# A change to a kernel

A Trainium2 kernel in raw Bass for eight cores. Each change is traced through the code before it is run; then its result is given, and at the end why.

## The inputs

From the reference program:

~~~python
D_MODEL = 2048
BATCH = 8
SEQ = 2048
DEPTH = 1
HEAD_DIM = 64
N_Q_HEADS = D_MODEL // HEAD_DIM
N_KV_HEADS = 4
GQA_GROUP = N_Q_HEADS // N_KV_HEADS
WINDOW = 128
GLA_HEADS = 4
GLA_DK = (D_MODEL // 2) // GLA_HEADS
GLA_DV = D_MODEL // GLA_HEADS
GLA_GATE_RANK = 16
GLA_GATE_NORMALIZER = 16.0
GLA_CHUNK = 64
FFN_HIDDEN = ((8 * D_MODEL // 3 + 255) // 256) * 256
RMS_EPS = 1e-6
MASK_VALUE = -1e30
IN_WIDTHS = (
    N_Q_HEADS * HEAD_DIM,
    N_KV_HEADS * HEAD_DIM,
    N_KV_HEADS * HEAD_DIM,
    GLA_HEADS * GLA_DK,
    GLA_HEADS * GLA_DK,
    GLA_HEADS * GLA_DV,
    GLA_GATE_RANK,
    GLA_HEADS * GLA_DV,
    D_MODEL,
    D_MODEL,
)
D_IN = sum(IN_WIDTHS)
kernel_name = "hybrid_swa_sink_gla_swiglu_block"
def setup_inputs(seed: int = 0) -> dict:
    key = jax.random.key(seed)
    ks = jax.random.split(key, 14)
    f32 = jnp.float32
    def normal(k, shape, scale):
        return jax.random.normal(k, shape, f32) * scale
    return {
        "x": jax.random.normal(ks[0], (BATCH, SEQ, D_MODEL), f32),
        "norm1_w": 1.0 + normal(ks[1], (DEPTH, D_MODEL), 0.02),
        "w_in": normal(ks[2], (DEPTH, D_MODEL, D_IN), D_MODEL ** -0.5),
        "gla_gate_w2": normal(ks[3], (DEPTH, GLA_GATE_RANK, GLA_HEADS * GLA_DK), GLA_GATE_RANK ** -0.5),
        "gla_gate_b": normal(ks[4], (DEPTH, GLA_HEADS * GLA_DK), 0.02),
        "attn_sinks": normal(ks[5], (DEPTH, N_Q_HEADS), 0.5),
        "gla_norm_w": 1.0 + normal(ks[6], (DEPTH, GLA_DV), 0.02),
        "w_out": normal(ks[7], (DEPTH, D_MODEL, D_MODEL), D_MODEL ** -0.5),
        "norm2_w": 1.0 + normal(ks[8], (DEPTH, D_MODEL), 0.02),
        "w_ffn_gate": normal(ks[9], (DEPTH, D_MODEL, FFN_HIDDEN), D_MODEL ** -0.5),
        "w_ffn_up": normal(ks[10], (DEPTH, D_MODEL, FFN_HIDDEN), D_MODEL ** -0.5),
        "w_ffn_down": normal(ks[11], (DEPTH, FFN_HIDDEN, D_MODEL), FFN_HIDDEN ** -0.5),
        "final_norm_w": 1.0 + normal(ks[12], (D_MODEL,), 0.02),
    }
~~~

## The kernel

This version passes the check below. Parts that the changes do not touch are left out, as marked.

~~~python
import numpy as np
import concourse.bass as bass
import concourse.mybir as mybir
from collections import deque
from concourse.bass_utils import run_bass_kernel_spmd
F32 = mybir.dt.float32
BF16 = mybir.dt.bfloat16
AF = mybir.ActivationFunctionType
ALU = mybir.AluOpType
D = 2048
T = 2048
HT = 1024
NTL = HT // 128
KC = D // 128
FF = 5632
HC = FF // 128
DIN = 12816
O_AQ, O_AK, O_AV, O_GQ, O_GK, O_GV, O_GLR, O_GR, O_GA, O_GB = (
    0, 2048, 2304, 2560, 3584, 4608, 6656, 6672, 8720, 10768)
EPS = 1e-6
NEG = -30000.0
KB = 1024
CELL = 256
RING = 4
PIECES = (15, 15, 14)
ENGS = ("pe", "act", "dve", "pool", "sp")
class Op:
    __slots__ = ("eng", "fn", "deps", "chan", "inc", "signal", "count", "is_dma", "seq")
class Sched:
    def __init__(self, nc):
        self.nc = nc
        self.streams = {e: [] for e in ENGS}
        self.last_w = {}
        self.readers = {}
        self.chan_ops = {}
        self.final_waits = []
    def op(self, eng, fn, reads=(), writes=(), dma=False, chan=None):
        o = Op()
        o.eng = eng
        o.fn = fn
        o.is_dma = dma
        o.inc = 16 if dma else 1
        o.chan = ("dma", chan) if dma else eng
        o.signal = bool(dma)
        o.count = None
        best = {}
        def add(d):
            if (not d.is_dma) and (not dma) and d.eng == eng and eng == "pe":
                return
            b = best.get(d.chan)
            if b is None or d.seq > b.seq:
                best[d.chan] = d
        for r in reads:
            w = self.last_w.get(r)
            if w is not None:
                add(w)
            if isinstance(r, tuple) and r[0] == "ps":
                for rd in self.readers.get(r, {}).values():
                    if rd.eng != eng:
                        add(rd)
        for r in writes:
            w = self.last_w.get(r)
            if w is not None:
                add(w)
            for rd in self.readers.get(r, {}).values():
                add(rd)
        o.deps = list(best.values())
        lst = self.chan_ops.setdefault(o.chan, [])
        o.seq = len(lst)
        lst.append(o)
        wset = set(writes)
        for r in wset:
            self.last_w[r] = o
            self.readers[r] = {}
        for r in reads:
            if r not in wset:
                self.readers.setdefault(r, {})[o.chan] = o
        self.streams[eng].append(o)
        return o
    def finalize_on(self, eng, ops):
        self.final_waits.append((eng, list(ops)))
    def emit(self):
# ... lines 83 to 92 left out
        for chan, ops in self.chan_ops.items():
# ... lines 94 to 100 left out
            if any_sig:
                sems[chan] = nc.alloc_semaphore(name="sm%d" % nsem)
# ... lines 103 to 132 left out
class Buf:
    def __init__(self, nc, name, base, off, shape, dt):
# ... lines 135 to 142 left out
        flat = nc.alloc_sbuf_tensor_at(name, [128, n], dt, offset=base + off)[:, :]
        self.flat = flat
# ... lines 145 to 150 left out
        self.end = off + n * self.es
    def k(self, r0=0, r1=None, c0=0, c1=None):
        r1 = self.rows if r1 is None else r1
        c1 = self.w if c1 is None else c1
        out = []
        for r in range(r0, r1):
            b0 = self.off + (r * self.w + c0) * self.es
            b1 = self.off + (r * self.w + c1) * self.es
            out.extend(range(b0 // CELL, (b1 + CELL - 1) // CELL))
        return out
    def f(self, c0, c1):
        b0 = self.off + c0 * self.es
        b1 = self.off + c1 * self.es
        return list(range(b0 // CELL, (b1 + CELL - 1) // CELL))
    @property
    def all(self):
        return self.f(0, self.n)
def build_nc():
    nc = bass.Bass("TRN2", target_bir_lowering=False)
    S = Sched(nc)
    def din(name, shape):
        return nc.dram_tensor(name, list(shape), F32, kind="ExternalInput").ap()
# ... lines 173 to 187 left out
    out = nc.dram_tensor("out", [T, D], F32, kind="ExternalOutput").ap()
    hd = nc.dram_tensor("hd", [T, D], F32, kind="Internal").ap()
    w2d = nc.dram_tensor("w2d", [96, 1024], BF16, kind="Internal").ap()
    sd = nc.dram_tensor("sd", [4, 128, 1024], F32, kind="Internal").ap()
# ... lines 192 to 196 left out
    TOTAL = 212736
# ... lines 198 to 200 left out
    def alloc(name, shape, dt, at=None):
        seen[name] = seen.get(name, 0) + 1
        nm = "%s%d" % (name, seen[name])
        if at is None:
            at = cur[0]
            b = Buf(nc, nm, base, at, shape, dt)
            cur[0] = (b.end + CELL - 1) // CELL * CELL
        else:
            b = Buf(nc, nm, base, at, shape, dt)
        assert b.end <= TOTAL, (shape, at, b.end)
        return b
# ... lines 212 to 214 left out
    pconst = alloc("pconst", [2], F32, at=512)
# ... lines 216 to 219 left out
    ssb = alloc("ssb", [64], F32)
    kprev = alloc("kprev", [4, 128], BF16)
    vprev = alloc("vprev", [4, 64], BF16)
# ... lines 223 to 226 left out
    X = alloc("X", [KC, HT], BF16)
    mT = alloc("mT", [KC, HT], BF16)
    M0 = cur[0]
    MSZ = TOTAL - M0
# ... lines 231 to 237 left out
    vT = alloc("vT", [NTL, 256], BF16, at=c + 8 * KB)
# ... lines 239 to 248 left out
    Sst = [alloc("Sst", [2, 512], F32, at=c + 4 * KB * j) for j in range(2)]
# ... lines 250 to 256 left out
    g_attm = [alloc("g_attm", [128], BF16, at=c + 31 * KB + 256 * j) for j in range(2)]
    g_sc = [alloc("g_sc", [3, 2, 8], F32, at=M0 + 75 * KB + 256 * j) for j in range(2)]
    qd = alloc("qd", [2, HT], BF16, at=M0 + 40 * KB)
    ki = alloc("ki", [2, HT], BF16, at=M0 + 44 * KB)
    eg = alloc("eg", [2, 512], F32, at=M0 + 48 * KB)
    ei = alloc("ei", [2, 512], F32, at=M0 + 52 * KB)
    gm_ = alloc("gm_", [2, 512], F32, at=M0 + 56 * KB)
    gl_ = alloc("gl_", [2, 512], F32, at=M0 + 60 * KB)
    w2S = alloc("w2S", [HT], BF16, at=M0 + 64 * KB)
    glrS = alloc("glrS", [HT], BF16, at=M0 + 66 * KB)
    gst = [alloc("gst", [96], BF16, at=M0 + 68 * KB + 256 * j) for j in range(2)]
    gr = [alloc("gr", [2, 64], F32, at=M0 + 69 * KB + 512 * j) for j in range(2)]
    wt = [alloc("wt", [HT], F32, at=M0 + 48 * KB + 4 * KB * j) for j in range(2)]
    wp = [alloc("wp", [HT], BF16, at=M0 + 56 * KB + 2 * KB * j) for j in range(3)]
    gnws = alloc("gnws", [512], F32, at=M0 + 72 * KB)
    scanm = alloc("scanm", [512], BF16, at=M0 + 74 * KB)
    hboff = [48, 52, 32, 36, 40, 44, 24, 28]
    hb = [alloc("hb", [D], BF16, at=M0 + o_ * KB) for o_ in hboff]
    hsl = [alloc("hsl", [512], F32, at=W0 + 3 * KB + 2 * KB * j) for j in range(4)]
    hw = [alloc("hw", [512], F32, at=W0 + 3 * KB + 2 * KB * j) for j in range(8)]
    silu = [alloc("silu", [512], BF16, at=W0 + KB * j) for j in range(3)]
    xnr = [alloc("xnr", [D], BF16, at=W0 + 11 * KB + 4 * KB * j) for j in range(2)]
    n2b = alloc("n2b", [D], F32, at=M0)
    fnw_sb = alloc("fnw_sb", [D], F32, at=W0 + 11 * KB)
    xn0 = [alloc("xn0", [D], BF16, at=M0 + 4 * KB * j) for j in range(9)]
    ps = [nc.alloc_psum_tensor("ps%d" % i, [128, 512], F32) for i in range(3)]
    psS = nc.alloc_psum_tensor("psS", [128, 4, 512], F32)
    ps += [psS[:, i, :] for i in range(4)]
    ps.append(nc.alloc_psum_tensor("ps7", [128, 512], F32))
    pools = {"m": [0, 1, 2], "s": [3, 4, 5, 6, 7]}
    pix = {"m": 0, "s": 0}
    def bank(p):
        lst = pools[p]
        b = lst[pix[p] % len(lst)]
        pix[p] += 1
        return b
    def trview(b):
        return ps[b][:, 0:256].bitcast(BF16).rearrange("p (a b) -> p a b", a=4)
    stc = [0]
    def scol():
        j = stc[0] % 64
        stc[0] += 1
        return stat.ap[:, j:j + 1], [("st", j)]
    wlist = []
    WQ = {"issued": 0, "used": 0}
    def wkeys(slot, part, nparts):
        return [("w", slot, q) for q in range(4) if q % nparts == part]
    def issue_load():
        i = WQ["issued"]
        if i >= len(wlist):
            return
        slot = i % RING
        parts = wlist[i]
        for p, (dst_fn, src) in enumerate(parts):
            S.op("pool", (lambda e, dst_fn=dst_fn, src=src, slot=slot: e.dma_start(out=dst_fn(wsl[slot].ap), in_=src)),
                 writes=wkeys(slot, p, len(parts)), dma=True, chan=("w", slot, p))
        WQ["issued"] = i + 1
    def take():
        i = WQ["used"]
        WQ["used"] = i + 1
        return i % RING
    def full(w_, src, c0, n=512):
        return [((lambda d, n=n: d[:, :, 0:n]), src[:, :, c0:c0 + n])]
    def wres(slot):
        return [("w", slot, q) for q in range(4)]
    def mm(mms, reads, writes):
        def fn(e):
            ins = None
            for (o_, l_, r_, s0, s1) in mms:
                ins = e.matmul(o_, lhsT=l_, rhs=r_, start=s0, stop=s1)
            return ins
        return S.op("pe", fn, reads=reads, writes=writes)
    def act(out_ap, in_ap, func, reads, writes, **kw):
        S.op("act", lambda e: e.activation(out=out_ap, in_=in_ap, func=func, **kw), reads=reads, writes=writes)
    def tt(eng, out_ap, a, b, op, reads, writes):
        S.op(eng, lambda e: e.tensor_tensor(out=out_ap, in0=a, in1=b, op=op), reads=reads, writes=writes)
    def stt(out_ap, a, sc, b, op0, op1, reads, writes):
        S.op("dve", lambda e: e.scalar_tensor_tensor(out=out_ap, in0=a, scalar=sc, in1=b, op0=op0, op1=op1),
             reads=reads, writes=writes)
    def ts(eng, out_ap, a, s1, s2, op0, op1, reads, writes):
        if s2 is None:
            S.op(eng, lambda e: e.tensor_scalar(out=out_ap, in0=a, scalar1=s1, scalar2=None, op0=op0), reads=reads,
                 writes=writes)
        else:
            S.op(eng, lambda e: e.tensor_scalar(out=out_ap, in0=a, scalar1=s1, scalar2=s2, op0=op0, op1=op1),
                 reads=reads, writes=writes)
    def copy(eng, out_ap, in_ap, reads, writes):
        if eng == "act":
            S.op("act", lambda e: e.copy(out=out_ap, in_=in_ap), reads=reads, writes=writes)
        else:
            S.op(eng, lambda e: e.tensor_copy(out=out_ap, in_=in_ap), reads=reads, writes=writes)
    def memset(eng, ap, v, writes):
        S.op(eng, lambda e: e.memset(ap, v), writes=writes)
    def spdma(out_ap, in_ap, reads, writes, chan):
        return S.op("sp", lambda e: e.dma_start(out=out_ap, in_=in_ap), reads=reads, writes=writes, dma=True, chan=chan)
    def rstd_pool(ss_ap, ss_k, n, f=1.0):
        t_ap, t_k = scol()
        ts("pool", t_ap, ss_ap, f / n, f * EPS, ALU.mult, ALU.add, ss_k, t_k)
        r_ap, r_k = scol()
        tt("pool", r_ap, t_ap, pconst.ap[:, 0:1], ALU.pow, t_k + ["pconst"], r_k)
        return r_ap, r_k
    chain_q = deque()
    side_q = deque()
    def step(q):
        while q:
            try:
                next(q[0])
                return
            except StopIteration:
                q.popleft()
    par = []
    def tick():
        step(chain_q)
        step(side_q)
        for gen in list(par):
            try:
                next(gen)
            except StopIteration:
                par.remove(gen)
    def drain_par():
        while par:
            for gen in list(par):
                try:
                    next(gen)
                except StopIteration:
                    par.remove(gen)
    def spaced(gen):
        for _ in gen:
            yield
            yield
    def sleep(n):
        for _ in range(n):
            yield
    def drain(q):
        while q:
            for _ in q.popleft():
                pass
    cst_tmp = alloc("cst_tmp", [4, 128], F32, at=W0)
    S.op("sp", lambda e: e.dma_start(out=nw.ap, in_=n1), writes=["nw"], dma=True, chan="c0")
    S.op("sp", lambda e: e.dma_start(out=cst_tmp.ap, in_=cst), writes=cst_tmp.all, dma=True, chan="c2")
    S.op("sp", lambda e: e.dma_start(out=sink.ap, in_=sink_l), writes=["sink"], dma=True, chan="c3")
    copy("dve", identb.ap, cst_tmp.ap[:, 0, :], cst_tmp.all, ["identb"])
    copy("dve", tri.ap, cst_tmp.ap[:, 1, :], cst_tmp.all, ["tri"])
    copy("dve", trip.ap, cst_tmp.ap[:, 2, :], cst_tmp.all, ["trip"])
    copy("dve", triq.ap, cst_tmp.ap[:, 3, :], cst_tmp.all, ["triq"])
    memset("dve", pconst.ap[:, 0:1], -0.5, ["pconst"])
    S.op("sp", lambda e: e.dma_start(out=gbias.ap, in_=gb_d), writes=["gbias"], dma=True, chan="c4")
    S.op("sp", lambda e: e.dma_start(out=w2m.ap, in_=w2m_d), writes=["w2m"], dma=True, chan="c5")
    for half in range(2):
        wlist.append([((lambda d: d[:, :, 0:256]), w_in_v[:, :, O_AV:O_AV + 256]),
                      ((lambda d: d[:, :, 256:272]), w_in_v[:, :, O_GLR:O_GLR + 16])])
        wlist.append(full(0, w_in_v, O_AK, 256))
        for kvh in range(4):
            wlist.append(full(0, w_in_v, O_AQ + kvh * 512))
            wlist.append(full(0, w_in_v, O_GA + kvh * 512))
        for h in range(4):
            wlist.append([((lambda d: d[:, :, 0:256]), w_in_v[:, :, O_GQ + h * 256:O_GQ + (h + 1) * 256]),
# ... lines 414 to 427 left out
    def xk(t):
        return X.k(0, KC, t * 128, (t + 1) * 128)
    XTB = [sum([xk(t) for t in range(tb * 4, tb * 4 + 4)], []) for tb in range(2)]
# ... lines 431 to 434 left out
            def tr(e, q=q, tv=tv):
                ins = None
                for j in range(4):
                    k = q * 4 + j
                    ins = e.transpose(out=tv[:, j, :], in_=src[:, k * 128:(k + 1) * 128], identity=identb.ap)
                return ins
# ... lines 441 to 444 left out
    def xbar(src, src_k, t):
        S.op("sp", lambda e: e.dma_start_transpose(out=X.ap[:, :, t * 128:(t + 1) * 128], in_=src), reads=src_k,
             writes=xk(t), dma=True, chan=("xb", t))
    def norm1_load(half, t, buf):
        r0 = half * HT + t * 128
        S.op("pool", lambda e: e.dma_start(out=buf.ap, in_=x[r0:r0 + 128, :]), writes=buf.all, dma=True,
             chan=("xn", buf.off))
    def norm1_tile(half, t, buf):
        ss, ssk = scol()
        S.op("act", lambda e: e.activation(out=X.ap[:, :, t * 128:(t + 1) * 128],
                                           in_=buf.ap.rearrange("p (a b) -> p a b", a=KC), func=AF.Square,
                                           accum_out=ss), reads=buf.all, writes=xk(t) + ssk)
        r, rk = rstd_pool(ss, ssk, D)
        yield
        ts("dve", buf.ap, buf.ap, r, None, ALU.mult, None, buf.all + rk, buf.all)
        yield
        transposes(buf.ap, buf.all, t)
        yield
    def grp_feat(slot, c0, m, tb, evac):
        b = bank("m")
        mm([(ps[b][0:m, :], wsl[slot].ap[:, k, c0:c0 + m], X.ap[:, k, tb * 512:(tb + 1) * 512], k == 0, k == KC - 1)
            for k in range(KC)], wres(slot) + XTB[tb], [("ps", b)])
        evac(b)
    def grp_tok(slot, c0, n, t, evac):
        b = bank("m")
        mm([(ps[b][:, 0:n], X.ap[:, k, t * 128:(t + 1) * 128], wsl[slot].ap[:, k, c0:c0 + n], k == 0, k == KC - 1)
            for k in range(KC)], wres(slot) + xk(t), [("ps", b)])
        evac(b)
    def glr_tr(t):
        yield
        b = bank("s")
        st_ = gst[t % 2]
        S.op("pe", lambda e: e.transpose(out=trview(b)[0:96, 0, :], in_=st_.ap, identity=identb.ap),
             reads=st_.all + ["identb"], writes=[("ps", b)])
        copy("act", glrS.ap[0:96, t * 128:(t + 1) * 128], trview(b)[0:96, 0, :], [("ps", b)],
             glrS.f(t * 128, (t + 1) * 128))
        yield
    def w2_split():
        w = [q.ap[0:96, :] for q in wt]
        p = [q.ap[0:96, :] for q in wp]
        spdma(w[0], w2r, [], wt[0].all, "w2r")
        yield
        yield
        copy("dve", p[0], w[0], wt[0].all, wp[0].all)
        tt("dve", w[1], w[0], p[0], ALU.subtract, wt[0].all + wp[0].all, wt[1].all)
        yield
        copy("dve", p[1], w[1], wt[1].all, wp[1].all)
        tt("dve", w[0], w[1], p[1], ALU.subtract, wt[1].all + wp[1].all, wt[0].all)
        yield
        copy("dve", p[2], w[0], wt[0].all, wp[2].all)
        o = w2S.ap[0:96, :]
        ts("dve", o, p[0], w2m.ap[0:96, 0:1], None, ALU.mult, None, wp[0].all + ["w2m"], w2S.all)
        yield
        for j in (1, 2):
            stt(o, p[j], w2m.ap[0:96, j:j + 1], o, ALU.mult, ALU.add, wp[j].all + ["w2m"] + w2S.all, w2S.all)
        spdma(w2d, o, w2S.all, ["w2d"], "w2d")
        yield
    def kv_stage(half, tb, vslot, slot):
        for t in range(tb * 4, tb * 4 + 4):
            def evv(b, t=t):
                copy("act", vT.ap[:, t, :], ps[b][:, 0:256], [("ps", b)], vT.k(t, t + 1))
                st_, r_ = gst[t % 2], gr[t % 2]
                z = ps[b][:, 256:272]
                copy("dve", st_.ap[:, 0:48].rearrange("p (a b) -> p a b", a=3),
                     z.unsqueeze(1).to_broadcast([128, 3, 16]), [("ps", b)], st_.all)
                tt("dve", r_.ap[:, 0, 0:16], z, st_.ap[:, 0:16], ALU.subtract, [("ps", b)] + st_.all, r_.all)
                copy("dve", st_.ap[:, 48:80].rearrange("p (a b) -> p a b", a=2),
                     r_.ap[:, 0, 0:16].unsqueeze(1).to_broadcast([128, 2, 16]), r_.all, st_.all)
                tt("dve", r_.ap[:, 1, 0:16], r_.ap[:, 0, 0:16], st_.ap[:, 48:64], ALU.subtract, r_.all + st_.all,
                   r_.all)
                copy("dve", st_.ap[:, 80:96], r_.ap[:, 1, 0:16], r_.all, st_.all)
                par.append(glr_tr(t))
            grp_tok(vslot, 0, 272, t, evv)
            tick()
        for kp in range(2):
            def evk(b, kp=kp):
                for a in range(2):
                    for dst in range(2):
                        kk = kp * 2 + a
                        copy("act" if dst else "dve",
                             kT[kk].ap[dst * 64:dst * 64 + 64, tb * 512:(tb + 1) * 512],
                             ps[b][a * 64:a * 64 + 64, :], [("ps", b)], kT[kk].f(tb * 512, (tb + 1) * 512))
            grp_feat(slot, kp * 128, 128, tb, evk)
            tick()
    def proj_unit(u, slots):
        kvh, tb = u
        st_ = (kvh * 2 + tb) % 2
        aq, asg = a_q[st_], a_sg[st_]
        for pr in range(4):
            def evq(b, pr=pr):
                copy("act", aq.ap[:, pr, :], ps[b][:, :], [("ps", b)], aq.k(pr, pr + 1))
            grp_feat(slots[0], pr * 128, 128, tb, evq)
            if pr == 3 and tb == 1:
                issue_load()
            tick()
        for pr in range(4):
            def evg(b, pr=pr):
                tmp = a_tmp[pr % 2]
                act(tmp.ap, ps[b][:, :], AF.Tanh, [("ps", b)], tmp.all, scale=0.5)
                ts("pool", asg.ap[:, pr, :], tmp.ap, 0.5, 0.5, ALU.mult, ALU.add, tmp.all, asg.k(pr, pr + 1))
            grp_feat(slots[1], pr * 128, 128, tb, evg)
            if pr == 3 and tb == 1:
                issue_load()
            tick()
    def vap(kvh, gblk):
        if gblk < 0:
            return vprev.ap[:, kvh, :], vprev.all
        return vT.ap[:, gblk, kvh * 64:(kvh + 1) * 64], vT.k(gblk, gblk + 1)
    SB = [("ps", 3 + i) for i in range(4)]
    sview = psS[:, :, :].rearrange("p b (c k) -> p (b c) k", c=2)
    def att_blocks(half):
        blocks = [(kvh, tb, n) for kvh in range(4) for tb in range(2) for n in range(4)]
        def scores(i):
            kvh, tb, n = blocks[i]
# ... lines 559 to 596 left out
        def exps(i):
            sm, sd_ = a_sm[i % 4], a_sd[i % 4]
            P = a_P[i % 2]
            for h in range(8):
                act(P.ap[:, h, :], a_sel.ap[:, h, :], AF.Exp, a_sel.k(h, h + 1) + sm.all, P.k(h, h + 1), scale=0.125,
                    bias=sm.ap[:, 1, h:h + 1])
            act(sd_.ap[:, 1, :], sd_.ap[:, 0, :], AF.Exp, sd_.all, sd_.all)
        def sums(i):
            sd_, P = a_sd[i % 4], a_P[i % 2]
            S.op("dve", lambda e: e.tensor_reduce(out=sd_.ap[:, 2, :], in_=P.ap, axis=mybir.AxisListType.X,
                                                  op=ALU.add), reads=P.all, writes=sd_.all)
            tt("dve", sd_.ap[:, 3, :], sd_.ap[:, 2, :], sd_.ap[:, 1, :], ALU.add, sd_.all, sd_.all)
            S.op("dve", lambda e: e.reciprocal(out=sd_.ap[:, 4, :], in_=sd_.ap[:, 3, :]), reads=sd_.all,
                 writes=sd_.all)
            tt("pool", P.ap, P.ap, sd_.ap[:, 4, :].unsqueeze(2).to_broadcast([128, 8, 128]), ALU.mult, P.all + sd_.all,
               P.all)
        tp = ps[7][:, :].bitcast(BF16).rearrange("p (a b) -> p a b", a=8)
        def trans(i):
            kvh, tb, n = blocks[i]
            P = a_P[i % 2]
            def tr(e):
                ins = None
                for h in range(8):
                    ins = e.transpose(out=tp[:, h, :], in_=P.ap[:, h, :], identity=identb.ap)
                return ins
# ... lines 622 to 644 left out
        N = len(blocks)
# ... lines 646 to 658 left out
    gbank = ["s"]
# ... lines 660 to 670 left out
        act(gl_.flat, gl_.flat, AF.Exp, gl_.all, gl_.all, scale=-1.0)
        act(gl_.flat, gl_.flat, AF.Ln, gl_.all, gl_.all, bias=1.0)
# ... lines 673 to 684 left out
    def gates_fin(h, tb):
        sc = g_sc[h % 2]
        act(eg.flat, gm_.flat, AF.Exp, gm_.all, eg.all, scale=1.0 / 16)
        act(ei.flat, gm_.flat, AF.Exp, gm_.all, ei.all, scale=-1.0 / 16)
        for j, (src, col) in enumerate(((gl_, 127), (gm_, 127), (gl_, 63))):
            v = src.flat.rearrange("p (a b c) -> p a b c", a=2, b=4)[:, :, :, col]
            act(sc.ap[:, j, :, tb * 4:(tb + 1) * 4], v, AF.Exp, src.all, [("gsc", h % 2, j, tb)], scale=1.0 / 16)
    def gates_side(h):
        for _ in gates_pre(h, 0):
            yield
        gates_fin(h, 0)
        yield
        for _ in gates_pre(h, 1):
            yield
    def s_init(half, h):
        st_ = Sst[h % 2]
        if half == 0:
            memset("pool", st_.flat, 0.0, st_.all)
        else:
            spdma(st_.flat, sd[h], [("sd", h)], st_.all, ("sl", h % 2))
    def chain_pair(half, h, t0):
        st_, sb_ = Sst[h % 2], Sbf[h % 2]
# ... lines 707 to 727 left out
            def tr(e):
                ins = None
                for dk in range(2):
                    ins = e.transpose(out=tv[:, dk, :], in_=ki.ap[:, dk, cs], identity=identb.ap)
                return ins
# ... lines 733 to 735 left out
        def c2(t):
# ... lines 737 to 748 left out
            G = g_G[t % 2]
# ... lines 750 to 763 left out
        def c3(t):
            G = g_G[t % 2]
            b = bank("s")
            tv = trview(b)
            def tr(e):
                ins = None
                for j in range(4):
                    ins = e.transpose(out=tv[:, j, :], in_=G.ap[:, j * 128:(j + 1) * 128], identity=identb.ap)
                return ins
            S.op("pe", tr, reads=G.all + ["identb"], writes=[("ps", b)])
            mk_ = mT.k(h * 4, h * 4 + 4, t * 128, (t + 1) * 128)
            mv = mT.ap[:, h * 4:(h + 1) * 4, t * 128:(t + 1) * 128]
            tt("dve", mv, tv, mv, ALU.add, [("ps", b)] + mk_, mk_)
# ... lines 777 to 782 left out
        yield
        c2(b_)
        yield
        c3(a)
        yield
        c3(b_)
        if t0 == NTL - 2 and half == 0:
            spdma(sd[h], st_.flat, st_.all, [("sd", h)], ("ss", h % 2))
        yield
    def gla_head(half, h):
        slot = take()
        for tb in range(2):
            for dk in range(2):
                def evq(b, dk=dk, tb=tb):
                    stt(qd.ap[:, dk, tb * 512:(tb + 1) * 512], ps[b][:, :], 1.0 / 16, eg.ap[:, dk, :], ALU.mult,
                        ALU.mult, [("ps", b)] + eg.k(dk, dk + 1), qd.k(dk, dk + 1, tb * 512, (tb + 1) * 512))
                grp_feat(slot, dk * 128, 128, tb, evq)
                tick()
            for dk in range(2):
                def evk(b, dk=dk, tb=tb):
                    tt("dve", ki.ap[:, dk, tb * 512:(tb + 1) * 512], ps[b][:, :], ei.ap[:, dk, :], ALU.mult,
                       [("ps", b)] + ei.k(dk, dk + 1), ki.k(dk, dk + 1, tb * 512, (tb + 1) * 512))
                grp_feat(slot, 256 + dk * 128, 128, tb, evk)
                if tb == 1 and dk == 1:
                    issue_load()
                tick()
            if tb == 0:
                gates_fin(h, 1)
        drain(chain_q)
        gbank[0] = "s"
        if h == 0 and half == 0:
            copy("pool", vprev.ap, vT.ap[:, NTL - 1, :].rearrange("p (a b) -> p a b", a=4), vT.k(NTL - 1, NTL),
                 vprev.all)
        if h + 1 < 4:
            side_q.append(gates_side(h + 1))
        s_init(half, h)
        sv, sr, sb2 = take(), take(), take()
        for p in range(4):
            if p > 0:
                chain_q.append(chain_pair(half, h, 2 * p - 2))
            for t in (2 * p, 2 * p + 1):
                def evv(b, t=t):
                    copy("act", g_v[t % 4].ap, ps[b][:, :], [("ps", b)], g_v[t % 4].all)
                grp_tok(sv, 0, 512, t, evv)
                if t == NTL - 1:
                    issue_load()
                tick()
            for t in (2 * p, 2 * p + 1):
                def evr(b, t=t):
                    tmp = g_tmp[t % 2]
                    rs = g_rs[t % 4]
                    act(tmp.ap, ps[b][:, :], AF.Tanh, [("ps", b)], tmp.all, scale=0.5)
                    stt(rs.ap, tmp.ap, 1.0, ps[b][:, :], ALU.add, ALU.mult, tmp.all + [("ps", b)], rs.all)
                grp_tok(sr, 0, 512, t, evr)
                if t == NTL - 1:
                    issue_load()
                tick()
            for t in (2 * p, 2 * p + 1):
                def evb(b, t=t):
                    tmp = g_tmp[t % 2]
                    rs = g_rs[t % 4]
                    act(tmp.ap, ps[b][:, :], AF.Tanh, [("ps", b)], tmp.all, scale=0.5)
                    stt(rs.ap, tmp.ap, 1.0, rs.ap, ALU.add, ALU.mult, tmp.all + rs.all, rs.all)
                    tt("pool", rs.ap, rs.ap, gnws.ap, ALU.mult, rs.all + gnws.all, rs.all)
# ... lines 847 to 853 left out
    def hview(half, t, g):
        r0 = half * HT + t * 128
        return hd[r0:r0 + 128, g * 512:(g + 1) * 512]
    def norm2_tile(t):
        s_, sk_ = scol()
        S.op("dve", lambda e: e.tensor_reduce(out=s_, in_=ssb.ap[:, t * 4:t * 4 + 4], axis=mybir.AxisListType.X,
                                              op=ALU.add),
             reads=[("ss", t, g) for g in range(4)], writes=sk_)
        r, rk = rstd_pool(s_, sk_, D)
        yield
        stt(hb[t].ap, hb[t].ap, r, n2b.ap, ALU.mult, ALU.mult, hb[t].all + rk + n2b.all, hb[t].all)
        xbar(hb[t].ap, hb[t].all, t)
        yield
    def wout_stage(half):
        seq = [(g, t) for g in range(4) for t in range(NTL)]
        slots = {}
        def xload(i):
            if i >= len(seq):
                return
            g, t = seq[i]
            r0 = half * HT + t * 128
            spdma(hw[i % 8].ap, x[r0:r0 + 128, g * 512:(g + 1) * 512], [], hw[i % 8].all, ("hl", i % 8))
        def hstore(i):
            if i < 0:
                return
            g, t = seq[i]
            spdma(hview(half, t, g), hw[i % 8].ap, hw[i % 8].all, [("h", half, t, g)], ("hs", i % 8))
        for i in range(6):
            xload(i)
        slot = None
        for i, (g, t) in enumerate(seq):
# ... lines 885 to 899 left out
            hk = hb[t].f(g * 512, (g + 1) * 512)
            ssc = ssb.ap[:, t * 4 + g:t * 4 + g + 1]
            S.op("act", lambda e, hs=hs, t=t, g=g, ssc=ssc: e.activation(
                out=hb[t].ap[:, g * 512:(g + 1) * 512], in_=hs.ap, func=AF.Square, accum_out=ssc),
                reads=hs.all, writes=hk + [("ss", t, g)])
            copy("act", hb[t].ap[:, g * 512:(g + 1) * 512], hs.ap, hs.all, hk)
            tick()
            if g == 3:
                par.append(norm2_tile(t))
        hstore(len(seq) - 1)
    def ffn_gu(half):
        n = [0]
        sls = [take(), take()]
        order = [(j, sub, 0) for j in range(2) for sub in range(2)]
        order += [(j, sub, 1) for j in range(2) for sub in range(2)]
        order += [(j, sub, tb) for j in range(2, HC // 2) for sub in range(2) for tb in range(2)]
        for j, sub, tb in order:
            if (j, sub, tb) == (0, 0, 1):
                drain_par()
            if (j, sub, tb) == (2, 0, 0) and half == 1:
                load_fnw()
                for t in range(NTL):
                    side_q.append(final_tile(t))
            if (sub, tb) == (0, 0) and j >= 2:
                sls.append(take())
            slot = sls[j]
            hc = j * 2 + sub
            bg = bank("m")
            mm([(ps[bg][:, :], wsl[slot].ap[:, k, sub * 128:(sub + 1) * 128],
                 X.ap[:, k, tb * 512:(tb + 1) * 512], k == 0, k == KC - 1) for k in range(KC)],
               wres(slot) + XTB[tb], [("ps", bg)])
            sl = silu[n[0] % 3]
            n[0] += 1
            act(sl.ap, ps[bg][:, :], AF.Silu, [("ps", bg)], sl.all)
            tick()
            bu = bank("m")
            mm([(ps[bu][:, :], wsl[slot].ap[:, k, 256 + sub * 128:256 + (sub + 1) * 128],
                 X.ap[:, k, tb * 512:(tb + 1) * 512], k == 0, k == KC - 1) for k in range(KC)],
               wres(slot) + XTB[tb], [("ps", bu)])
            tt("dve", ffT.ap[:, hc, tb * 512:(tb + 1) * 512], ps[bu][:, :], sl.ap, ALU.mult,
               [("ps", bu)] + sl.all, ffT.k(hc, hc + 1, tb * 512, (tb + 1) * 512))
            if (sub, tb) == (1, 1):
                issue_load()
            tick()
    out_dmas = []
    def final_rstd(half, t):
        s_, sk_ = scol()
        S.op("dve", lambda e: e.tensor_reduce(out=s_, in_=ssb.ap[:, 32 + t * 4:32 + t * 4 + 4],
                                              axis=mybir.AxisListType.X, op=ALU.add),
             reads=[("ssy", t, g) for g in range(4)], writes=sk_)
        return rstd_pool(s_, sk_, D)
    def final_stt(dst, dk_, r, rk, g):
        stt(dst, dst, r, fnw_sb.ap[:, g * 512:(g + 1) * 512], ALU.mult, ALU.mult,
            dk_ + rk + fnw_sb.f(g * 512, (g + 1) * 512), dk_)
    def final_store(half, t, g, src, sk_, chan):
        r0 = half * HT + t * 128
        out_dmas.append(spdma(out[r0:r0 + 128, g * 512:(g + 1) * 512], src, sk_, [("out", half, t, g)], chan))
    def final_tile(t):
        r, rk = final_rstd(0, t)
# ... lines 959 to 961 left out
        for _ in sleep(2):
# ... lines 963 to 967 left out
        for _ in sleep(3):
            yield
    tail_ring = []
    def tail_loads(t):
        for g in range(3):
            q = (3 * t + g) % 8
            spdma(tail_ring[q].ap, hview(1, t, g), [("h", 1, t, g)], tail_ring[q].all, ("tl", q))
    def tail_final(t, hslot):
        r, rk = final_rstd(1, t)
        yield
        for g in range(4):
            if t >= 4:
                src, sk_ = yX.ap[:, t - 4, g * 512:(g + 1) * 512], yX.k(t - 4, t - 3, g * 512, (g + 1) * 512)
                ch = ("yo", t, g)
            elif g == 3:
                src, sk_, ch = hsl[hslot].ap, hsl[hslot].all, ("hs", hslot)
            else:
                q = (3 * t + g) % 8
                src, sk_, ch = tail_ring[q].ap, tail_ring[q].all, ("ts", q)
            final_stt(src, sk_, r, rk, g)
            final_store(1, t, g, src, sk_, ch)
        if t in (0, 1):
            yield
            tail_loads(t + 2)
    def load_fnw():
        spdma(fnw_sb.ap, fnw, [], fnw_sb.all, "fnw")
    def down_evac(half, t, g, b, j):
        hs = hsl[j]
        keep = half == 1 and t >= 4
        if keep:
            dst = yX.ap[:, t - 4, g * 512:(g + 1) * 512]
            dk_ = yX.k(t - 4, t - 3, g * 512, (g + 1) * 512)
        else:
            dst, dk_ = hs.ap, hs.all
        tt("dve", dst, ps[b][:, :], hs.ap, ALU.add, [("ps", b)] + hs.all, dk_)
        jk = silu[t % 3]
        ssc = ssb.ap[:, 32 + t * 4 + g:32 + t * 4 + g + 1]
        S.op("act", lambda e: e.activation(out=jk.ap, in_=dst, func=AF.Square, accum_out=ssc), reads=dk_,
             writes=jk.all + [("ssy", t, g)])
        if not keep and not (half == 1 and g == 3):
            spdma(hview(half, t, g), hs.ap, hs.all, [("h", half, t, g)], ("hs", j))
    def norm1_one(t):
        buf = xnr[t % 2]
        norm1_load(1, t, buf)
        for _ in sleep(7):
            yield
        ss, ssk = scol()
        S.op("act", lambda e: e.activation(out=X.ap[:, :, t * 128:(t + 1) * 128],
                                           in_=buf.ap.rearrange("p (a b) -> p a b", a=KC), func=AF.Square,
                                           accum_out=ss), reads=buf.all, writes=xk(t) + ssk)
        r, rk = rstd_pool(ss, ssk, D)
        for _ in sleep(2):
            yield
        ts("dve", buf.ap, buf.ap, r, None, ALU.mult, None, buf.all + rk, buf.all)
        xbar(buf.ap, buf.all, t)
        for _ in sleep(4):
            yield
        xt = X.ap[:, :, t * 128:(t + 1) * 128]
        tt("dve", xt, xt, nw.ap.unsqueeze(2).to_broadcast([128, KC, 128]), ALU.mult, xk(t) + ["nw"], xk(t))
        yield
    def norm1_col(t0):
        for _ in sleep(8 * t0):
            yield
        for t in range(t0, NTL, 2):
            for _ in norm1_one(t):
                yield
    def down_stage(half):
        pools["m"], pools["s"] = [0, 1, 2, 3, 4], [5, 6, 7]
        seq = [(g, t) for g in range(4) for t in range(NTL)]
        def hload(i):
            if i < len(seq):
                g, t = seq[i]
                spdma(hsl[i % 4].ap, hview(half, t, g), [("h", half, t, g)], hsl[i % 4].all, ("hl", i % 4))
# ... lines 1041 to 1043 left out
        np3 = len(PIECES)
        def part(p, t, b, slot):
            np_, k0 = PIECES[p], offs[p]
            mm([(ps[b][:, :], ffT.ap[:, k0 + q, t * 128:(t + 1) * 128], wsl[slot].ap[:, q, :],
                 (p == 0 and q == 0), (p == np3 - 1 and q == np_ - 1)) for q in range(np_)],
               wres(slot) + ffT.k(k0, k0 + np_, t * 128, (t + 1) * 128), [("ps", b)])
        for g in range(3):
# ... lines 1051 to 1054 left out
            for tg in (0, 4):
                bs = [bank("m") for _ in range(4)]
                for p in range(np3):
                    for t in range(tg, tg + 4):
# ... lines 1059 to 1061 left out
                        if p == np3 - 1:
                            i = g * NTL + t
                            down_evac(half, t, g, bs[t - tg], i % 4)
                            hload(i + 3)
                        tick()
        sl = [take() for _ in PIECES]
        if half == 1:
            fr = [q for q in range(RING) if q not in sl][0]
            tail_ring.extend([alloc("tail", [512], F32, at=wsl[fr].off + 2 * KB * q) for q in range(8)])
            memset("pool", tail_ring[0].ap, 0.0, wres(fr) + sum([q.all for q in tail_ring], []))
            tail_loads(0)
            tail_loads(1)
        for t in range(NTL):
            b = bank("m")
            for p in range(np3):
                part(p, t, b, sl[p])
                if t == NTL - 1:
                    issue_load()
                if p < 2:
                    tick()
            i = 3 * NTL + t
            down_evac(half, t, 3, b, i % 4)
            if half == 1:
                par.append(tail_final(t, i % 4))
            tick()
            hload(i + 3)
        drain(side_q)
        drain_par()
        pools["m"], pools["s"] = [0, 1, 2], [3, 4, 5, 6, 7]
    for t in range(4):
        norm1_load(0, t, xn0[t])
    issue_load()
    issue_load()
    for t in range(4, 8):
        norm1_load(0, t, xn0[t])
    issue_load()
    issue_load()
    for t in range(4):
        for _ in norm1_tile(0, t, xn0[t]):
            pass
    for half in range(2):
        if half == 0:
            def n1b():
                for t in range(4, 8):
                    for _ in norm1_tile(0, t, xn0[t]):
                        yield
            side_q.append(n1b())
        if half == 1:
            spdma(w2S.ap[0:96, :], w2d, ["w2d"], w2S.all, "w2S")
        S.op("sp", lambda e: e.dma_start(out=gnws.ap, in_=gnw), writes=gnws.all, dma=True, chan="gnw")
        memset("dve", scanm.ap, 1.0, scanm.all)
        memset("dve", scanm.ap.rearrange("p (a b) -> p a b", a=4)[:, :, 0:1], 0.0, scanm.all)
        vsl, ksl = take(), take()
        kv_stage(half, 0, vsl, ksl)
        drain(side_q)
        ts("dve", nsink.ap, sink.ap, -1.0, None, ALU.mult, None, ["sink"], nsink.all)
        if half == 0:
            side_q.append(w2_split())
        kv_stage(half, 1, vsl, ksl)
        issue_load()
        issue_load()
        if half == 0:
            for kk in range(4):
                copy("pool", kprev.ap[:, kk, :], kT[kk].ap[:, HT - 128:HT], kT[kk].f(HT - 128, HT), kprev.k(kk, kk + 1))
        for kvh in range(4):
            slots = (take(), take())
            for tb in range(2):
                proj_unit((kvh, tb), slots)
                if (kvh, tb) == (0, 0):
                    chain_q.append(att_blocks(half))
            if kvh == 1:
                gbank[0] = "m"
                side_q.append(spaced(gates_side(0)))
        drain(side_q)
        for h in range(4):
            gla_head(half, h)
# ... lines 1138 to 1144 left out
def _consts():
    j = np.arange(128)[:, None]
    i = np.arange(128)[None, :]
    cst = np.zeros((128, 4, 128), np.float32)
    cst[:, 0, :] = np.eye(128, dtype=np.float32)
    cst[:, 1, :] = np.where(j <= i, 1.0, 0.0)
    cst[:, 2, :] = np.where(j > i, 1.0, 0.0)
    cst[:, 3, :] = np.where(i <= j, 1.0, 0.0)
    return cst
def _w2m():
    m = np.zeros((128, 4), np.float32)
    for blk, piece in enumerate((0, 1, 2, 0, 1, 0)):
        m[blk * 16:(blk + 1) * 16, piece] = 1.0
    return m
def _col_layout(v):
    return np.ascontiguousarray(np.asarray(v, np.float32).reshape(KC, 128).T)
def make_in_maps(inputs, ncores=8):
# ... lines 1162 to 1167 left out
    shared = {
# ... lines 1169 to 1178 left out
        "w2r": np.ascontiguousarray(np.tile(f(inputs["gla_gate_w2"])[0], (6, 1))),
# ... lines 1180 to 1189 left out
def kernel(**inputs):
    nc = build_nc()
    in_maps = make_in_maps(inputs, 8)
    res = run_bass_kernel_spmd(nc, in_maps, core_ids=list(range(8)))
    return np.stack([np.asarray(r["out"], dtype=np.float32) for r in res.results], axis=0)
~~~

## The check

Each version is built for the chip and then run in the instruction-level simulator with its race detector on. The run must end, and the outputs must be finite and agree with the reference within bounds. A version can fail by a data race, a semaphore race, a deadlock, NaN or inf, wrong values, a read of memory that it has not written, or a refusal by the build. The simulator fills memory that was never written with NaN and refuses most reads of bytes that still belong to an earlier tile.

## Change 1, to the kernel above

~~~diff
--- before.py
+++ after.py
@@ -264,8 +264,8 @@
     gl_ = alloc("gl_", [2, 512], F32, at=M0 + 60 * KB)
     w2S = alloc("w2S", [HT], BF16, at=M0 + 64 * KB)
     glrS = alloc("glrS", [HT], BF16, at=M0 + 66 * KB)
-    gst = [alloc("gst", [96], BF16, at=M0 + 68 * KB + 256 * j) for j in range(2)]
-    gr = [alloc("gr", [2, 64], F32, at=M0 + 69 * KB + 512 * j) for j in range(2)]
+    gst = [alloc("gst", [96], BF16, at=M0 + 68 * KB + 256 * j) for j in range(4)]
+    gr = [alloc("gr", [2, 64], F32, at=M0 + 69 * KB + 512 * j) for j in range(4)]
     wt = [alloc("wt", [HT], F32, at=M0 + 48 * KB + 4 * KB * j) for j in range(2)]
     wp = [alloc("wp", [HT], BF16, at=M0 + 56 * KB + 2 * KB * j) for j in range(3)]
     gnws = alloc("gnws", [512], F32, at=M0 + 72 * KB)
@@ -276,9 +276,9 @@
     hw = [alloc("hw", [512], F32, at=W0 + 3 * KB + 2 * KB * j) for j in range(8)]
     silu = [alloc("silu", [512], BF16, at=W0 + KB * j) for j in range(3)]
     xnr = [alloc("xnr", [D], BF16, at=W0 + 11 * KB + 4 * KB * j) for j in range(2)]
-    n2b = alloc("n2b", [D], F32, at=M0)
+    n2b = alloc("n2b", [D], F32, at=M0 + 12 * KB)
     fnw_sb = alloc("fnw_sb", [D], F32, at=W0 + 11 * KB)
-    xn0 = [alloc("xn0", [D], BF16, at=M0 + 4 * KB * j) for j in range(9)]
+    xn0 = [alloc("xn0", [D], BF16, at=M0 + o_ * KB) for o_ in (0, 4, 12, 16, 20, 24, 28, 32)]
     ps = [nc.alloc_psum_tensor("ps%d" % i, [128, 512], F32) for i in range(3)]
     psS = nc.alloc_psum_tensor("psS", [128, 4, 512], F32)
     ps += [psS[:, i, :] for i in range(4)]
@@ -392,6 +392,8 @@
             for _ in q.popleft():
                 pass
     cst_tmp = alloc("cst_tmp", [4, 128], F32, at=W0)
+    memset("dve", pconst.ap, -0.5, ["pconst"])
+    act(ssb.ap[:, 0:1], pconst.ap[:, 0:1], AF.Square, ["pconst"], [("ss", 0, 0)])
     S.op("sp", lambda e: e.dma_start(out=nw.ap, in_=n1), writes=["nw"], dma=True, chan="c0")
     S.op("sp", lambda e: e.dma_start(out=cst_tmp.ap, in_=cst), writes=cst_tmp.all, dma=True, chan="c2")
     S.op("sp", lambda e: e.dma_start(out=sink.ap, in_=sink_l), writes=["sink"], dma=True, chan="c3")
@@ -399,7 +401,6 @@
     copy("dve", tri.ap, cst_tmp.ap[:, 1, :], cst_tmp.all, ["tri"])
     copy("dve", trip.ap, cst_tmp.ap[:, 2, :], cst_tmp.all, ["trip"])
     copy("dve", triq.ap, cst_tmp.ap[:, 3, :], cst_tmp.all, ["triq"])
-    memset("dve", pconst.ap[:, 0:1], -0.5, ["pconst"])
     S.op("sp", lambda e: e.dma_start(out=gbias.ap, in_=gb_d), writes=["gbias"], dma=True, chan="c4")
     S.op("sp", lambda e: e.dma_start(out=w2m.ap, in_=w2m_d), writes=["w2m"], dma=True, chan="c5")
     for half in range(2):
@@ -472,8 +473,9 @@
         evac(b)
     def glr_tr(t):
         yield
+        yield
         b = bank("s")
-        st_ = gst[t % 2]
+        st_ = gst[t % 4]
         S.op("pe", lambda e: e.transpose(out=trview(b)[0:96, 0, :], in_=st_.ap, identity=identb.ap),
              reads=st_.all + ["identb"], writes=[("ps", b)])
         copy("act", glrS.ap[0:96, t * 128:(t + 1) * 128], trview(b)[0:96, 0, :], [("ps", b)],
@@ -499,23 +501,24 @@
             stt(o, p[j], w2m.ap[0:96, j:j + 1], o, ALU.mult, ALU.add, wp[j].all + ["w2m"] + w2S.all, w2S.all)
         spdma(w2d, o, w2S.all, ["w2d"], "w2d")
         yield
-    def kv_stage(half, tb, vslot, slot):
-        for t in range(tb * 4, tb * 4 + 4):
-            def evv(b, t=t):
-                copy("act", vT.ap[:, t, :], ps[b][:, 0:256], [("ps", b)], vT.k(t, t + 1))
-                st_, r_ = gst[t % 2], gr[t % 2]
-                z = ps[b][:, 256:272]
-                copy("dve", st_.ap[:, 0:48].rearrange("p (a b) -> p a b", a=3),
-                     z.unsqueeze(1).to_broadcast([128, 3, 16]), [("ps", b)], st_.all)
-                tt("dve", r_.ap[:, 0, 0:16], z, st_.ap[:, 0:16], ALU.subtract, [("ps", b)] + st_.all, r_.all)
-                copy("dve", st_.ap[:, 48:80].rearrange("p (a b) -> p a b", a=2),
-                     r_.ap[:, 0, 0:16].unsqueeze(1).to_broadcast([128, 2, 16]), r_.all, st_.all)
-                tt("dve", r_.ap[:, 1, 0:16], r_.ap[:, 0, 0:16], st_.ap[:, 48:64], ALU.subtract, r_.all + st_.all,
-                   r_.all)
-                copy("dve", st_.ap[:, 80:96], r_.ap[:, 1, 0:16], r_.all, st_.all)
-                par.append(glr_tr(t))
-            grp_tok(vslot, 0, 272, t, evv)
-            tick()
+    def v_group(t, vslot):
+        def evv(b):
+            st_, r_ = gst[t % 4], gr[t % 4]
+            z, r1 = r_.ap[:, 0, 0:16], r_.ap[:, 1, 0:16]
+            zk, rk = r_.k(0, 1), r_.k(1, 2)
+            copy("act", z, ps[b][:, 256:272], [("ps", b)], zk)
+            copy("act", vT.ap[:, t, :], ps[b][:, 0:256], [("ps", b)], vT.k(t, t + 1))
+            copy("pool", st_.ap[:, 0:48].rearrange("p (a b) -> p a b", a=3), z.unsqueeze(1).to_broadcast([128, 3, 16]),
+                 zk, st_.all)
+            tt("pool", r1, z, st_.ap[:, 0:16], ALU.subtract, zk + st_.all, rk)
+            copy("pool", st_.ap[:, 48:80].rearrange("p (a b) -> p a b", a=2), r1.unsqueeze(1).to_broadcast([128, 2, 16]),
+                 rk, st_.all)
+            tt("pool", z, r1, st_.ap[:, 48:64], ALU.subtract, rk + st_.all, zk)
+            copy("pool", st_.ap[:, 80:96], z, zk, st_.all)
+            par.append(glr_tr(t))
+        grp_tok(vslot, 0, 272, t, evv)
+        tick()
+    def k_groups(tb, slot):
         for kp in range(2):
             def evk(b, kp=kp):
                 for a in range(2):
@@ -526,7 +529,7 @@
                              ps[b][a * 64:a * 64 + 64, :], [("ps", b)], kT[kk].f(tb * 512, (tb + 1) * 512))
             grp_feat(slot, kp * 128, 128, tb, evk)
             tick()
-    def proj_unit(u, slots):
+    def proj_unit(u, slots, half):
         kvh, tb = u
         st_ = (kvh * 2 + tb) % 2
         aq, asg = a_q[st_], a_sg[st_]
@@ -545,6 +548,8 @@
             grp_feat(slots[1], pr * 128, 128, tb, evg)
             if pr == 3 and tb == 1:
                 issue_load()
+            if u == (0, 0) and pr == 0:
+                chain_q.append(att_blocks(half))
             tick()
     def vap(kvh, gblk):
         if gblk < 0:
@@ -786,7 +791,7 @@
         c3(a)
         yield
         c3(b_)
-        if t0 == NTL - 2 and half == 0:
+        if t0 == NTL - 2 and half == 0 and h < 3:
             spdma(sd[h], st_.flat, st_.all, [("sd", h)], ("ss", h % 2))
         yield
     def gla_head(half, h):
@@ -808,14 +813,17 @@
                 tick()
             if tb == 0:
                 gates_fin(h, 1)
-        drain(chain_q)
-        gbank[0] = "s"
-        if h == 0 and half == 0:
-            copy("pool", vprev.ap, vT.ap[:, NTL - 1, :].rearrange("p (a b) -> p a b", a=4), vT.k(NTL - 1, NTL),
-                 vprev.all)
-        if h + 1 < 4:
-            side_q.append(gates_side(h + 1))
-        s_init(half, h)
+        def settle():
+            drain(chain_q)
+            gbank[0] = "s"
+            if h == 0 and half == 0:
+                copy("pool", vprev.ap, vT.ap[:, NTL - 1, :].rearrange("p (a b) -> p a b", a=4), vT.k(NTL - 1, NTL),
+                     vprev.all)
+            if h + 1 < 4:
+                side_q.append(gates_side(h + 1))
+            s_init(half, h)
+        if h > 0:
+            settle()
         sv, sr, sb2 = take(), take(), take()
         for p in range(4):
             if p > 0:
@@ -827,6 +835,8 @@
                 if t == NTL - 1:
                     issue_load()
                 tick()
+                if h == 0 and t == 1:
+                    settle()
             for t in (2 * p, 2 * p + 1):
                 def evr(b, t=t):
                     tmp = g_tmp[t % 2]
@@ -907,6 +917,8 @@
             if g == 3:
                 par.append(norm2_tile(t))
         hstore(len(seq) - 1)
+        if half == 0:
+            spdma(sd[3], Sst[1].flat, Sst[1].all, [("sd", 3)], ("ss", 1))
     def ffn_gu(half):
         n = [0]
         sls = [take(), take()]
@@ -1009,7 +1021,7 @@
     def norm1_one(t):
         buf = xnr[t % 2]
         norm1_load(1, t, buf)
-        for _ in sleep(7):
+        for _ in sleep(10):
             yield
         ss, ssk = scol()
         S.op("act", lambda e: e.activation(out=X.ap[:, :, t * 128:(t + 1) * 128],
@@ -1071,53 +1083,60 @@
             memset("pool", tail_ring[0].ap, 0.0, wres(fr) + sum([q.all for q in tail_ring], []))
             tail_loads(0)
             tail_loads(1)
-        for t in range(NTL):
-            b = bank("m")
+        for tg, step_ in ((0, 4), (4, 1), (5, 1), (6, 1), (7, 1)):
+            bs = [bank("m") for _ in range(step_)]
             for p in range(np3):
-                part(p, t, b, sl[p])
-                if t == NTL - 1:
-                    issue_load()
-                if p < 2:
+                for t in range(tg, tg + step_):
+                    part(p, t, bs[t - tg], sl[p])
+                    if t == NTL - 1:
+                        issue_load()
+                    if p == np3 - 1:
+                        i = 3 * NTL + t
+                        down_evac(half, t, 3, bs[t - tg], i % 4)
+                        if half == 1:
+                            par.append(tail_final(t, i % 4))
+                        if t > 0:
+                            hload(i + 2)
                     tick()
-            i = 3 * NTL + t
-            down_evac(half, t, 3, b, i % 4)
-            if half == 1:
-                par.append(tail_final(t, i % 4))
-            tick()
-            hload(i + 3)
         drain(side_q)
         drain_par()
         pools["m"], pools["s"] = [0, 1, 2], [3, 4, 5, 6, 7]
-    for t in range(4):
+    n1g = [norm1_tile(0, t, xn0[t]) for t in range(NTL)]
+    def norm_step(t, n=1):
+        if t < NTL:
+            for _ in range(n):
+                next(n1g[t])
+    for t in (0, 1):
         norm1_load(0, t, xn0[t])
     issue_load()
+    for t in (2, 3):
+        norm1_load(0, t, xn0[t])
     issue_load()
     for t in range(4, 8):
         norm1_load(0, t, xn0[t])
-    issue_load()
-    issue_load()
-    for t in range(4):
-        for _ in norm1_tile(0, t, xn0[t]):
-            pass
     for half in range(2):
-        if half == 0:
-            def n1b():
-                for t in range(4, 8):
-                    for _ in norm1_tile(0, t, xn0[t]):
-                        yield
-            side_q.append(n1b())
         if half == 1:
             spdma(w2S.ap[0:96, :], w2d, ["w2d"], w2S.all, "w2S")
         S.op("sp", lambda e: e.dma_start(out=gnws.ap, in_=gnw), writes=gnws.all, dma=True, chan="gnw")
-        memset("dve", scanm.ap, 1.0, scanm.all)
-        memset("dve", scanm.ap.rearrange("p (a b) -> p a b", a=4)[:, :, 0:1], 0.0, scanm.all)
         vsl, ksl = take(), take()
-        kv_stage(half, 0, vsl, ksl)
-        drain(side_q)
+        if half == 0:
+            norm_step(0)
+            norm_step(1)
+            issue_load()
+            issue_load()
+            norm_step(0, 2)
+        for tb in range(2):
+            for t in range(tb * 4, tb * 4 + 4):
+                if half == 0:
+                    norm_step(t + 2)
+                    norm_step(t + 1, 2)
+                v_group(t, vsl)
+            k_groups(tb, ksl)
+        memset("pool", scanm.ap, 1.0, scanm.all)
+        memset("pool", scanm.ap.rearrange("p (a b) -> p a b", a=4)[:, :, 0:1], 0.0, scanm.all)
         ts("dve", nsink.ap, sink.ap, -1.0, None, ALU.mult, None, ["sink"], nsink.all)
         if half == 0:
             side_q.append(w2_split())
-        kv_stage(half, 1, vsl, ksl)
         issue_load()
         issue_load()
         if half == 0:
@@ -1126,9 +1145,7 @@
         for kvh in range(4):
             slots = (take(), take())
             for tb in range(2):
-                proj_unit((kvh, tb), slots)
-                if (kvh, tb) == (0, 0):
-                    chain_q.append(att_blocks(half))
+                proj_unit((kvh, tb), slots, half)
             if kvh == 1:
                 gbank[0] = "m"
                 side_q.append(spaced(gates_side(0)))
~~~

### Trace

**Step 1. Hunks in order.**
- `gst`, `gr`: two slots become four.
- `n2b`: moves from M0 to M0+12 KB. `xn0`: eight buffers at new offsets that skip 8–12 KB.
- `pconst` memset moves first and covers both columns; a Square into `ssb` column 0 follows it.
- `glr_tr`: one more yield, index `t % 4`.
- `kv_stage` becomes `v_group` and `k_groups`; the gate split moves from dve on PSUM to pool on SBUF.
- `att_blocks` is queued inside unit (0,0), at `pr == 0` of the gate loop.
- The `sd[3]` store moves to the end of `wout_stage`.
- `settle()` for h = 0 runs after v-group t = 1.
- `norm1_one` sleeps 10. The last g of `down_stage` is regrouped, with `hload(i + 2)`.
- Norm1 start-up goes through `n1g`; `scanm` memsets move to pool, later.

**Step 2. Space of `gst` and `gr`.** Four `gst` at 256 B steps fill 68–69 KB. Four `gr` of 512 B fill 69–71 KB, and `gnws` starts at 72 KB. A `gr` row is 64·4 = 256 B, one CELL, so `r_.k(0, 1)` and `r_.k(1, 2)` are distinct cells. No overlap among `gst`, `gr` and `gnws`.

**Step 3. The pool split.** Act copies `ps[b][:, 256:272]` to `z` in SBUF, so pool never reads PSUM, which the Trainium skill's PSUM page forbids. Then hi goes to columns 0:48, `r1 = z - hi`, mid to 48:80, `z = r1 - mid`, lo to 80:96. All 96 columns are written, in the order of `_w2m`'s blocks (0,1,2,0,1,0). Pool-after-pool reads need a wait, as the GPSIMD page warns; `add` skips a same-engine dependency only for `pe`, so each is recorded. `emit` is partly left out.

**Step 4. Can `gst[t % 4]` be overwritten before its transpose?** For t = 0, the ticks after v0 and v1 reach the two yields, and the tick after v2 issues the transpose. Slot 0 is refilled at v4. For t = 7, the ticks after v7, kp 0 and kp 1 suffice, so `glrS` is complete before the projections.

**Step 5. Start-up norm.** `norm1_tile` has three yields: statistics, scale, transposes. Before the loop, tile 0 gets 1 + 2 steps and tile 1 gets 1. At t = 0, tile 2 gets 1 and tile 1 gets 2, then v0. At t = 3, tile 5 gets 1 and tile 4 gets 2, so `k_groups(0)` has tiles 0–3 in X. At t = 6, tile 7 gets its last two; t = 7 only skips. Every X tile precedes its reader.
`vT` at c+8 KB falls in the gap of `xn0` if c is M0; the line setting c is left out. Tiles 5–7 wait in 24–36 KB during `k_groups(0)`. Where `kT` lies is not printed.
`vsl, ksl = take(), take()` needs slots 0 and 1, both issued already. The other two loads follow, so four are issued in all, equal to RING.

**Step 6. `pconst` and `ssb`.** The memset is recorded under "pconst" before the Square reads it. The later `accum_out` to column 0 writes the same key ("ss", 0, 0), and act-on-act dependencies are kept. Closed.

**Step 7. `w2_split` now runs during unit (0,0). Does it overwrite attention data?** It uses 48–62 KB through `wt` and `wp`. `gates_side(0)` already runs beside attention and uses `eg`, `ei`, `gm_`, `gl_`, all of 48–64 KB, so live attention buffers cannot be there. `side_q` is first in, first out, so `w2S` is complete before `gates_side(0)`. `scanm` is set before both.

**Step 8. Early `att_blocks`.** It starts at unit 0's fifth tick, after all four `evq`. Ticks 5, 6 and 7 come before the gate evacuation of pr 3, so the first three steps must not read `asg` row 3. The body is partly left out. Scores, `exps`, `sums` and `trans` must come before the gated product, and `a_sm` and `a_sd` are four deep, which suits a lag. The later reuse of `a_q` and `a_sg` gains four ticks. No printed line contradicts the start.

**Step 9. Late `settle` for h = 0.** Up to its drain there are 4 + 56 + 8 + 2 = 70 ticks for 32 blocks. `g_v[0]` and `g_v[1]` are written before `drain(chain_q)` and before the copy of `vT` row 7 to `vprev`. The question is whether they overlap `vT`, `a_P` or `a_sg`. The `g_v` allocation is left out, so this stays open. `s_init`, the chain of p = 1 and `gbank[0] = "s"` all come after the drain.

**Step 10. `n2b` and `sd[3]`.** Head 3 uses `Sst[1]` at c+4 to c+8 KB. The old `n2b` at M0..8 KB would cover it if c is M0; the new one is at 12–20 KB. The lowest `hb` is at 24 KB, so `wout_stage`'s printed writes spare `Sst[1]`. The old `n2b` load could only follow head 3's chain, whose last act was the `sd` store, so the move does not reach live chain data. Half 1 reads `sd[3]` through ("sd", 3).

**Step 11. Last g of `down_stage`.** Four of the five "m" banks hold t = 0..3, and each is evacuated at p = 2 before a later group can take it.
Loads up to i = 26 come from g = 2. Then t = 1 loads 27, t = 2 loads 28, and t = 5 loads 31; each precedes its use.
In half 1, load 28 overwrites `hsl[0]`, which `tail_final(0)` needs. Its first step runs at t = 0's tick and its second, which reads `hsl[0]`, at t = 1's tick. `hload(28)` comes at t = 2, one tick later. For slot 3, `tail_final(3)` reads at t = 4's first tick and load 31 comes at t = 5.
`tail_loads(2)` is issued at t = 2's tick, and `tail_final(2)` reads at t = 3's. Closed.

**Step 12. `sleep(10)`.** `drain(side_q)` and `drain_par()` end `down_stage`, so half 1's X is complete whatever the spacing.

**Step 13. Weighing.** Dependencies are recorded in program order, so neither a race nor a wait cycle follows from any printed line. What remains is data overwritten in program order, at Step 9 (`g_v` before the drain), and data read before it is written, at Step 8 (`asg` row 3); both rest on unprinted lines. The riskiest printed access, `hsl[0]` under `hload(i + 2)`, is closed by the tick at t = 1 that runs `final_stt`. A pass is forecast.

Verdict before the run: it passes the check (chance of passing: 78 in 100).

### Result

The version passed the check.

## Why change 1 passed

A near version read memory that it had not written, or went out of bounds:

~~~text
RuntimeError: Attempt to read data for sbuf tensor Sst2_90 (id: 53) accessed memory that's potentially conflicting with
  - n2b1_161 (line 143, 
~~~

From that version to this one:

~~~diff
--- before.py
+++ after.py
@@ -277,5 +277,5 @@
     silu = [alloc("silu", [512], BF16, at=W0 + KB * j) for j in range(3)]
     xnr = [alloc("xnr", [D], BF16, at=W0 + 11 * KB + 4 * KB * j) for j in range(2)]
-    n2b = alloc("n2b", [D], F32, at=M0)
+    n2b = alloc("n2b", [D], F32, at=M0 + 12 * KB)
     fnw_sb = alloc("fnw_sb", [D], F32, at=W0 + 11 * KB)
     xn0 = [alloc("xn0", [D], BF16, at=M0 + o_ * KB) for o_ in (0, 4, 12, 16, 20, 24, 28, 32)]
@@ -1102,7 +1102,9 @@
         drain_par()
         pools["m"], pools["s"] = [0, 1, 2], [3, 4, 5, 6, 7]
-    def norm_now(t):
-        for _ in norm1_tile(0, t, xn0[t]):
-            pass
+    n1g = [norm1_tile(0, t, xn0[t]) for t in range(NTL)]
+    def norm_step(t, n=1):
+        if t < NTL:
+            for _ in range(n):
+                next(n1g[t])
     for t in (0, 1):
         norm1_load(0, t, xn0[t])
@@ -1113,6 +1115,4 @@
     for t in range(4, 8):
         norm1_load(0, t, xn0[t])
-    issue_load()
-    issue_load()
     for half in range(2):
         if half == 1:
@@ -1121,10 +1121,14 @@
         vsl, ksl = take(), take()
         if half == 0:
-            norm_now(0)
-            norm_now(1)
+            norm_step(0)
+            norm_step(1)
+            issue_load()
+            issue_load()
+            norm_step(0, 2)
         for tb in range(2):
             for t in range(tb * 4, tb * 4 + 4):
-                if half == 0 and t >= 2:
-                    norm_now(t)
+                if half == 0:
+                    norm_step(t + 2)
+                    norm_step(t + 1, 2)
                 v_group(t, vsl)
             k_groups(tb, ksl)
~~~

The easiest break is the delayed store of head 3's state. The change adds `and h < 3` in `chain_pair` and issues `spdma(sd[3], Sst[1].flat, ...)` at the end of `wout_stage`, so `Sst[1]`, 4 KB at `c + 4 * KB`, must survive that stage. What keeps it is `n2b` at `M0 + 12 * KB`, which spans 12 to 20 KB; the lowest `hb` starts at 24 KB.

The near version had `n2b` at `M0`, spanning 0 to 8 KB. Its message names the pair: a read of `Sst2_90`, the second `Sst`, conflicts with `n2b1_161`. Of the listed differences, only the `n2b` line moves either buffer. The definition of `c` is left out, but the message fits `c` equal to `M0`, with `Sst[1]` at 4 to 8 KB.

The original kernel also had `n2b` at `M0`. There the condition lacked `h < 3`, so the store was issued in `chain_pair`; the line that loads `n2b` is left out, but since that version passed, the store must come ahead of it.

The deciding rule comes from the message: in the simulator most reads of a tensor are refused while its bytes still belong to another that has taken them. `Sched` follows cells in program order, so it would only order the late store after the overwrite. By the code, a chip would then save norm weights as head 3's state for half 1; not run.

The trace in hindsight. The forecast was right. Step 10 decided it: it found that `n2b` at M0 would cover `Sst[1]` and that 12–20 KB does not, which is the pair the message names.

Step 3 leans on the GPSIMD page too widely: the page warns of partitions that a different core wrote, and these Pool operations all start at partition 0, so each core reads back only what it wrote itself. Recounted: 70 ticks before the drain, loads 27, 28 and 31 at t = 1, 2 and 5, and the last norm steps at t = 6.

Step 5 (`c`, place of `kT`), Step 7 (attention buffers outside 48–62 KB), Step 8 (`asg` row 3), Step 9 (`g_v` before the drain) and Step 10 (when `n2b` is loaded) rested on left-out lines or inference. The pass settles the doubts of Steps 8 and 9 for the simulator only.

To carry over. When a store of a buffer is moved later in program order, list every tensor placed over that buffer's bytes and written between the old and new positions; a tracker that follows program order will not report the overwrite.
